# A change to a kernel

A Trainium2 kernel in Tile for eight cores. Each change is traced through the code before it is run; then its result is given, and at the end why.

## The inputs

From the reference program:

~~~python
D_MODEL = 2048
BATCH = 1
SEQ = 512
DEPTH = 1
MEM_LEN = 256
DA_HEADS = 4
DA_HEAD_DIM = 128
DA_V_DIM = 2 * DA_HEAD_DIM
RET_HEADS = 4
RET_QK_DIM = 128
RET_V_DIM = 256
MIX_WIDTH = DA_HEADS * DA_V_DIM + RET_HEADS * RET_V_DIM
COL_SIZES = (
    DA_HEADS * 2 * DA_HEAD_DIM,
    DA_HEADS * 2 * DA_HEAD_DIM,
    DA_HEADS * DA_V_DIM,
    RET_HEADS * RET_QK_DIM,
    RET_HEADS * RET_QK_DIM,
    RET_HEADS * RET_V_DIM,
    RET_HEADS * RET_V_DIM,
)
IN_COLS = sum(COL_SIZES)
XATTN_HEADS = 4
XATTN_HEAD_DIM = D_MODEL // XATTN_HEADS
D_FF = ((8 * D_MODEL + 3 * 256 - 1) // (3 * 256)) * 256
BLOCK = 128
CHUNK = 128
NORM_EPS = 1e-6
NEG_INF = -1e30
kernel_name = "hybrid_diffattn_retention_block"
_drawn_inputs = setup_float32
def setup_float32(seed: int = 0) -> dict:
    key = jax.random.key(0)
    ks = jax.random.split(key, 24)
    f32 = jnp.float32
    def w(k, shape, fan_in):
        return jax.random.normal(k, shape, f32) * fan_in ** -0.5
    def gain(k, shape):
        return 1.0 + 0.02 * jax.random.normal(k, shape, f32)
    return {
        "x": jax.random.normal(ks[0], (BATCH, SEQ, D_MODEL), f32),
        "mem": jax.random.normal(ks[1], (BATCH, MEM_LEN, D_MODEL), f32),
        "norm_mix_g": gain(ks[2], (DEPTH, D_MODEL)),
        "w_in": w(ks[3], (DEPTH, D_MODEL, IN_COLS), D_MODEL),
        "lambda_q1": 0.1 * jax.random.normal(ks[4], (DEPTH, DA_HEAD_DIM), f32),
        "lambda_k1": 0.1 * jax.random.normal(ks[5], (DEPTH, DA_HEAD_DIM), f32),
        "lambda_q2": 0.1 * jax.random.normal(ks[6], (DEPTH, DA_HEAD_DIM), f32),
        "lambda_k2": 0.1 * jax.random.normal(ks[7], (DEPTH, DA_HEAD_DIM), f32),
        "da_subln_g": gain(ks[8], (DEPTH, DA_V_DIM)),
        "w_o": w(ks[9], (DEPTH, MIX_WIDTH, D_MODEL), MIX_WIDTH),
        "norm_x_g": gain(ks[10], (DEPTH, D_MODEL)),
        "norm_mem_g": gain(ks[11], (DEPTH, D_MODEL)),
        "w_xq": w(ks[12], (DEPTH, D_MODEL, D_MODEL), D_MODEL),
        "w_xk": w(ks[13], (DEPTH, D_MODEL, D_MODEL), D_MODEL),
        "w_xv": w(ks[14], (DEPTH, D_MODEL, D_MODEL), D_MODEL),
        "w_xo": w(ks[15], (DEPTH, D_MODEL, D_MODEL), D_MODEL),
        "norm_ffn_g": gain(ks[16], (DEPTH, D_MODEL)),
        "w_gate": w(ks[17], (DEPTH, D_MODEL, D_FF), D_MODEL),
        "w_up": w(ks[18], (DEPTH, D_MODEL, D_FF), D_MODEL),
        "w_down": w(ks[19], (DEPTH, D_FF, D_MODEL), D_FF),
        "norm_f_g": gain(ks[20], (D_MODEL,)),
    }
def setup_float32(seed=0):
    import zlib
    import numpy as np
    out = dict(_drawn_inputs(seed))
    spreads = {}
    factors = {'lambda_q1': 6.996,
     'da_subln_g': 5.815,
     'norm_x_g': 8.0,
     'norm_mem_g': 8.0,
     'norm_ffn_g': 4.615,
     'norm_f_g': 2.872}
    for name, (base, spread) in spreads.items():
        noise = np.random.default_rng([zlib.crc32(name.encode()), seed]).standard_normal(out[name].shape)
        drawn = base * np.exp(spread * noise) if base else spread * noise
        out[name] = __import__('jax').numpy.asarray(drawn.astype(out[name].dtype))
    for name, factor in factors.items():
        out[name] = (out[name] * factor).astype(out[name].dtype)
    return out
def setup_inputs():
    return {k: jnp.asarray(v).astype(jnp.bfloat16) for k, v in setup_float32(0).items()}
~~~

## The kernel

This version passes the check below. Parts that the changes do not touch are left out, as marked.

~~~python
import math
import numpy as np
from concourse import mybir
import concourse.bass as bass
BF = mybir.dt.bfloat16
HF = mybir.dt.float16
F32 = mybir.dt.float32
I32 = mybir.dt.int32
ACT = mybir.ActivationFunctionType
ALU = mybir.AluOpType
AX = mybir.AxisListType
G8 = [list(range(8))]
# ... lines 13 to 51 left out
def kernel(tc, ins, outs):
    nc = tc.nc
    V, S, P, T, Q = nc.vector, nc.scalar, nc.gpsimd, nc.tensor, nc.sync
# ... lines 55 to 65 left out
    with tc.sbuf_pool(name="sb", bufs=1) as sp, tc.sbuf_pool(name="wk", bufs=2) as wp, \
# ... lines 67 to 69 left out
        def big():
            return pp.tile([128, 512], F32, name="pb", tag="b")
        def fbank():
            return pf.tile([128, 512], F32, name="pfb", tag="f")
        def small(shape, dt):
            return pq.tile(shape, dt, name="pss", tag="s")
        def collective(srcs, dsts, pats, stream=None):
            with tc.collective(replica_groups=G8, shared_outs=[d for d in dsts], sems=1, stream=stream) as cc:
                (r,) = cc.sems
                tot = 0
                for s, d, pat in zip(srcs, dsts, pats):
                    tot += cc.remote_dma_broadcast_einops(d, s, remote_sem=r, repeat=pat)
                cc.wait_inc(r, tot, acquire=[d for d in dsts])
# ... lines 83 to 86 left out
        gm = sp.tile([128, 2, 16], BF, name="gm")
# ... lines 88 to 101 left out
        idf, cst = idc[:, 0:128], idc[:, 128:136]
        load_x(0, 1)
        load_w(S, pid_a, 0, 1)
        Q.dma_start_transpose(out=gm[:, 0:1, :], in_=ins["norm_mix_g"][0].rearrange("(k p) -> k p", p=128))
# ... lines 106 to 114 left out
        for i, nm in enumerate(("lambda_q1", "lambda_k1", "lambda_q2", "lambda_k2")):
            P.dma_start(out=lamr[:, i, :], in_=ins[nm][0:1, :])
        P.dma_start(out=gsub[:], in_=ins["da_subln_g"][0].rearrange("(t p) -> p t", p=128))
        P.dma_start(out=gxb[:, 0:2], in_=ins["norm_x_g"][0].rearrange("(t p) -> p t", p=128))
        P.dma_start(out=gxb[:, 2:4], in_=ins["norm_ffn_g"][0].rearrange("(t p) -> p t", p=128))
        tabv = tab_d[bass.ds(pid * 128, 128), :]
        Q.dma_start(out=tab[:], in_=tabv[:, 0:1024])
        Q.dma_start(out=idc[:], in_=tabv[:, 1024:1160])
        memT = sp.tile([128, 16, 256], BF, name="memT", tag="G0")
        Q.dma_start_transpose(out=memT[:], in_=mem2d[:, :])
        Q.dma_start_transpose(out=gm[:, 1:2, :], in_=ins["norm_mem_g"][0].rearrange("(k p) -> k p", p=128))
        wvx = sp.tile([128, 16, 256], BF, name="wvx", tag="G1")
        Q.dma_start(out=wvx[:], in_=ins["w_xv"][0].rearrange("(k p) c -> p k c", p=128))
        wk = sp.tile([128, 16, 512], BF, name="wk", tag="D")
        wkv = ins["w_xk"][0].rearrange("(k p) c -> p k c", p=128)
        for a in (0, 8):
            Q.dma_start(out=wk[:, a:a + 8], in_=wkv[:, a:a + 8])
        WqT = sp.tile([128, 4, 2048], BF, name="WqT", tag="B")
        Q.dma_start_transpose(out=WqT[:], in_=ins["w_xq"][0])
        Q.dma_start_transpose(out=xoT[:], in_=x2d[:, bass.ds(pid * 256, 256)])
# ... lines 135 to 137 left out
        def bulk(out, in_, depth=3):
            d = Q.dma_start(out=out, in_=in_)
            if len(paced) >= depth:
                tc.add_manual_dep(d.ins, paced[-depth].ins.name, mybir.DependencyInfo(
                    mybir.DependencyClass.Sync, mybir.DependencyReason.DATA), reason="prefetch depth")
            paced.append(d)
        for dst, nm in ((wo, "w_o"), (wxo, "w_xo")):
            src = ins[nm][0].rearrange("(k p) c -> p k c", p=128)
            for a in (0, 8):
                bulk(dst[:, a:a + 8], src[:, a:a + 8])
        ones = sp.tile([128, 128], F32, name="ones")
        V.memset(ones[:], 1.0)
        mean1 = sp.tile([128, 1], BF, name="mean1")
        V.memset(mean1[:], 1.0 / 2048.0)
        gmf = sp.tile([128, 2, 16], F32, name="gmf")
        V.tensor_copy(gmf[:, 0, :], gm[:, 0, :])
        def rsqrt(out, ms, w):
            m = wp.tile([128, 4], F32, name="nm", tag="nm")
            t = wp.tile([128, 4], F32, name="nt", tag="nt")
            m, t = m[:, 0:w], t[:, 0:w]
            V.tensor_scalar(m, ms, -0.5, -0.5 * EPS, ALU.mult, ALU.add)
            yield
            V.tensor_scalar(out.bitcast(I32), m.bitcast(I32), -0.5, 519526879.0, ALU.mult, ALU.add)
            yield
            for _ in range(2):
                if w == 1:
                    V.tensor_scalar(t, out, out, m, ALU.mult, ALU.mult)
                else:
                    V.tensor_tensor(t, out, out, ALU.mult)
                    yield
                    V.tensor_tensor(t, t, m, ALU.mult)
                yield
                V.scalar_tensor_tensor(out, t, 1.5, out, ALU.add, ALU.mult)
                yield
        def run(*gens):
            gens = list(gens)
            while gens:
                for g in list(gens):
                    try:
                        next(g)
# ... lines 178 to 187 stand in the diff
        def square_group(src, width, a, n, col, first):
            sq = wp.tile([128, n, width], BF, name="sq", tag="rows", bufs=2)
            S.activation(sq[:], src[:, a:a + n, :], ACT.Square)
            m = n // 2
            while m > 1:
                V.tensor_tensor(sq[:, 0:m], sq[:, 0:m], sq[:, m:2 * m], ALU.add)
                m //= 2
            ac = acc[:, col, 0:width]
            if first:
                V.tensor_tensor(ac, sq[:, 0], sq[:, 1], ALU.add)
# ... lines 198 to 215 stand in the diff
            for s in range(4):
                T.matmul(pj[s][:], W[:, k, s * 128:(s + 1) * 128], xg[:, k, :], start=(k == 0), stop=(k == 15))
            for t in range(4):
                T.matmul(pj[4 + t // 2][:, (t % 2) * 256:(t % 2) * 256 + 256], xg[:, k, t * 128:(t + 1) * 128],
                         W[:, k, 512:768], start=(k == 0 and t % 2 == 0), stop=(k == 15), skip_group_check=True)
        scale_x(0)
        proj(0)
        scale_x(1)
        proj(1)
        for k in (2, 3):
            scale_x(k)
        for k in (2, 3):
            proj(k)
        for k in range(4, 8):
            scale_x(k)
        square_group(xT, 512, 0, 4, 0, True)
        for k in range(4, 8):
            proj(k)
        square_group(xT, 512, 4, 4, 0, False)
        for k in range(8, 16):
            scale_x(k)
        square_group(xT, 512, 8, 4, 0, False)
# ... lines 238 to 244 stand in the diff
        V.tensor_copy(gxf[:], gxb[:])
        gda = sp.tile([128, 2], F32, name="gda")
        V.tensor_scalar(gda[:], gsub[:], cst[:, 3:4], None, ALU.mult)
        ltmp = sp.tile([1, 2, 128], F32, name="ltmp")
        ldot = sp.tile([1, 4], F32, name="ldot")
        for i in range(2):
            V.tensor_tensor_reduce(out=ltmp[:, i, :], in0=lamr[:, 2 * i, :], in1=lamr[:, 2 * i + 1, :],
                                   scale=1.0, scalar=0.0, op0=ALU.mult, op1=ALU.add, accum_out=ldot[:, i:i + 1])
# ... lines 253 to 260 stand in the diff
        V.tensor_copy(coef[:, 0:1], cst[:, 0:1])
# ... lines 262 to 273 stand in the diff
        c01 = cv[:, 0:2, :]
        vv = cv[:, 2:4, :].rearrange("p a (b f) -> p (a b) f", b=2)
        Fg = sp.tile([128, 2, 512], F32, name="Fg", tag="T1")
# ... lines 277 to 283 stand in the diff
            yield
            V.tensor_tensor(k0t[:, h], pj[2][:, h], rbx[:, h], ALU.mult)
            yield
            V.scalar_tensor_tensor(q0[:, h], c01[:, 0, h], cst[:, 2:3], kr[:], ALU.mult, ALU.add)
            yield
            V.tensor_tensor(c01[:, 1, h], pj[1][:, h], rbx[:, h], ALU.mult)
            yield
        def values(hf):
            for t in range(2 * hf, 2 * hf + 2):
# ... lines 293 to 322 stand in the diff
                for k in range(16):
                    T.matmul(ps[:, 0:128], wk[:, k, c * 128:(c + 1) * 128], mg[:, k, bass.ds(jt, 128)],
                             start=(k == 0), stop=(k == 15))
                    if k % 8 == 7:
                        yield
                V.tensor_tensor(xkT[:, c, :], ps[:, 0:128], rbm[:, bass.ds(jv, 128)], ALU.mult)
        def fill_m():
            for g in range(4):
                ps = fbank()
                for d in range(4):
                    for c in range(4):
                        T.matmul(ps[:, d * 128:(d + 1) * 128], WqT[:, c, (g * 4 + d) * 128:(g * 4 + d + 1) * 128],
                                 xkT[:, c, :], start=(c == 0), stop=(c == 3))
                    if d % 2:
                        yield
                S.copy(M[:, g * 4:g * 4 + 4, :], ps[:].rearrange("p (d k) -> p d k", d=4))
        def fill_n():
            for h in range(4):
                for j in range(2):
                    ps = fbank()
                    for c in range(4):
                        T.matmul(ps[:, 0:256], xvall[:, 2 * h + c // 2, c % 2, j * 128:(j + 1) * 128],
                                 wxo[:, 4 * h + c, :], start=(c == 0), stop=(c == 3))
                    V.tensor_copy(N[:, 2 * h + j, :], ps[:, 0:256])
                    yield
        def chain(*gens):
            for g in gens:
                yield from g
        fillers = chain(fill_xv(), fill_xk(), fill_m(), fill_n())
        def fill(n):
            for _ in range(n):
                next(fillers, None)
        mixed = [sp.tile([128, 2, 256], HF, name="mixed%d" % i) for i in range(2)]
        mixall = [sp.tile([128, 8, 2, 256], HF, name="mixall%d" % i, tag="G%d" % (2 + i)) for i in range(2)]
        hs = [dict() for _ in range(4)]
        def score(i):
            n = (i + 1) * 128
            qs = slice(i * 128, (i + 1) * 128)
            d = hs[i]
            if i < 2:
                b = small([128, 2, 256], F32)
                d["s"] = [b[:, 0, 0:n], b[:, 1, 0:n]]
            else:
                d["s"] = [big()[:, 0:n], big()[:, 0:n]]
            T.matmul(d["s"][0], q0[:, qs], k0t[:, 0:n], start=True, stop=True)
            T.matmul(d["s"][1], c01[:, 1, qs], k1t[:, 0:n], start=True, stop=True)
        def soft(i):
            n = (i + 1) * 128
            u0 = 384 - i * 128
            d = hs[i]
            st = d["st"] = wp.tile([128, 8], F32, name="st", tag="st")
            d["e"] = []
            for c in range(2):
                bt = wp.tile([128, 512], F32, name="bt", tag="bt", bufs=3)
                V.tensor_tensor_reduce(out=bt[:, 0:n], in0=d["s"][c], in1=biasT[:, u0:u0 + n], scale=-1.0,
                                       scalar=3.0e38, op0=ALU.add, op1=ALU.min, accum_out=st[:, c:c + 1])
                e = wp.tile([128, 512], HF, name="e%d" % c, tag="e%d" % c)
                S.activation(e[:, 0:n], bt[:, 0:n], ACT.Exp, bias=st[:, c:c + 1], scale=-1.0,
# ... lines 381 to 407 stand in the diff
            d = hs[i]
# ... lines 409 to 472 stand in the diff
        x2 = sp.tile([128, 2, 512], F32, name="x2", tag="T1")
        x2b = sp.tile([128, 2, 512], BF, name="x2b", tag="T5")
        def hilo(pl, o, ms, n):
            V.tensor_copy(pl[:, o:o + n], ms)
            V.tensor_tensor(pl[:, o + n:o + 2 * n], ms, pl[:, o:o + n], ALU.subtract)
        def residual(hf, banks, res, xt, gcol, name, dt):
            ts = slice(hf * 256, hf * 256 + 256)
            pl = wp.tile([128, 516], dt, name="pl" + name, tag="pl")
            sq = wp.tile([128, 2, 256], BF, name="sq" + name, tag="rows", bufs=2)
            for c in range(2):
                V.tensor_tensor(xt[:, c, ts], banks[c], res[:, c, ts], ALU.add)
                S.activation(sq[:, c, :], xt[:, c, ts], ACT.Square)
                V.tensor_scalar(pl[:, c * 256:(c + 1) * 256], xt[:, c, ts], gxf[:, gcol + c:gcol + c + 1], None, ALU.mult)
            ps = small([128, 2], F32)
            for t in range(2):
                for c in range(2):
                    T.matmul(ps[:, t:t + 1], sq[:, c, t * 128:(t + 1) * 128], mean1[:], start=(c == 0), stop=(c == 1))
            hilo(pl, 512, ps[:], 2)
            return pl
        def half_stats(every, name):
            ms = wp.tile([128, 2], F32, name="hss" + name, tag="hss")
            V.tensor_reduce(ms[:], every[:, :, 512:516].rearrange("p r (h t) -> p t r h", h=2), AX.XY, ALU.add)
            r = sp.tile([128, 2], F32, name="hr" + name)
            run(rsqrt(r[:], ms[:], 2))
            return r
        x1all = [sp.tile([128, 8, 516], HF, name="x1all%d" % i, tag=("D" if i == 0 else "G0")) for i in range(2)]
        PTall = [sp.tile([128, 8, 256], HF, name="PTall%d" % i, tag="T%d" % (2 + i)) for i in range(2)]
        x2all = [sp.tile([128, 8, 516], BF, name="x2all%d" % i, tag=("G2" if i == 0 else "G0")) for i in range(2)]
        def out_proj(hf):
            banks = [big(), big()]
            for c in range(2):
                for k in range(16):
                    T.matmul(banks[c][:, 0:256], wo[:, k, c * 128:(c + 1) * 128], mixall[hf][:, k // 2, k % 2, :],
                             start=(k == 0), stop=(k == 15))
            pl = residual(hf, [b[:, 0:256] for b in banks], xoT, x1, 0, "a", HF)
            collective([pl[:]], [x1all[hf][:]], ["R p f -> S p R f"], stream=hf)
        cs = [dict() for _ in range(2)]
        def cross_scores(hf):
            d = cs[hf]
            ps = big()[:, 0:256].rearrange("p (t k) -> p t k", t=2)
            for t in range(2):
                for k in range(16):
                    T.matmul(ps[:, t, :], x1all[hf][:, k // 2, (k % 2) * 256 + t * 128:(k % 2) * 256 + t * 128 + 128],
                             M[:, k, :], start=(k == 0), stop=(k == 15))
            r1 = half_stats(x1all[hf], "a%d" % hf)
# ... lines 518 to 521 left out
            nm = sp.tile([128, 2], F32, name="nm%d" % hf)
            V.tensor_reduce(nm[:], ps, AX.X, ALU.max)
            V.tensor_tensor(sm[:, 0, :], nm[:], rs[:, 1, :], ALU.mult)
            E = d["E"] = wp.tile([128, 2, 128], F32, name="E%d" % hf, tag="f1k", bufs=4)
            for t in range(2):
                S.activation(E[:, t, :], ps[:, t, :], ACT.Exp, bias=sm[:, 0, t:t + 1], scale=rs[:, 0, t:t + 1],
                             accum_out=sm[:, 1, t:t + 1])
            d["all"] = sp.tile([128, 8, 4], F32, name="small_all%d" % hf)
            collective([sm[:].rearrange("p a t -> p (a t)")], [d["all"][:]], ["R p f -> S p R f"], stream=hf)
        def cross_merge(hf):
            d = cs[hf]
            pr = sp.tile([128, 2, 4], F32, name="pr%d" % hf)
            V.tensor_copy(pr[:], d["all"][:, bass.ds(pairv, 2), :])
            mn = sp.tile([128, 2], F32, name="mn%d" % hf)
            V.tensor_tensor(mn[:], pr[:, 0, 0:2], pr[:, 1, 0:2], ALU.min)
            dm = sp.tile([128, 3, 2], F32, name="dm%d" % hf)
            for j in range(2):
                V.tensor_tensor(dm[:, j, :], mn[:], pr[:, j, 0:2], ALU.subtract)
            V.tensor_tensor(dm[:, 2, :], mn[:], d["sm"][:, 0, :], ALU.subtract)
            em = sp.tile([128, 3, 2], F32, name="em%d" % hf)
            S.activation(em[:], dm[:], ACT.Exp)
            V.tensor_tensor(em[:, 0:2, :], em[:, 0:2, :], pr[:, :, 2:4], ALU.mult)
            V.tensor_tensor(em[:, 0, :], em[:, 0, :], em[:, 1, :], ALU.add)
            V.reciprocal(em[:, 0, :], em[:, 0, :])
            V.tensor_tensor(em[:, 2, :], em[:, 2, :], em[:, 0, :], ALU.mult)
            Pn = sp.tile([128, 2, 128], HF, name="Pn%d" % hf)
            pt = small([128, 2, 128], HF)
            for t in range(2):
                V.tensor_scalar(Pn[:, t, :], d["E"][:, t, :], em[:, 2, t:t + 1], None, ALU.mult)
                T.transpose(pt[:, t, :], Pn[:, t, :], idh[:])
            PT = sp.tile([128, 2, 128], HF, name="PT%d" % hf)
            V.tensor_copy(PT[:], pt[:])
            collective([PT[:].rearrange("p t f -> p (t f)")], [PTall[hf][:]], ["R p f -> S p R f"], stream=hf)
        def cross_out(hf):
            ts = slice(hf * 256, hf * 256 + 256)
            banks = [big(), big()]
            for c in range(2):
                for k in range(8):
                    T.matmul(banks[c][:, 0:256], N[:, k, c * 128:(c + 1) * 128], PTall[hf][:, k, :],
                             start=(k == 0), stop=(k == 7))
            pl = residual(hf, [b[:, 0:256] for b in banks], x1, x2, 2, "b", BF)
# ... lines 563 to 576 stand in the diff
        cross_out(1)
        wdA = sp.tile([128, 32, 256], BF, name="wdA", tag="B")
        wdB = sp.tile([128, 12, 256], BF, name="wdB", tag="G1")
        def wd(k):
            return wdA[:, k, :] if k < 32 else wdB[:, k - 32, :]
        wdv = ins["w_down"][0].rearrange("(r q) c -> r q c", q=704)
# ... lines 583 to 596 stand in the diff
        hall = [[haD[:, 0], haD[:, 1], hC[:, 0:2048].rearrange("p (r c f) -> p r c f", r=8, c=1)],
                [hC[:, 4096:8192].rearrange("p (r c f) -> p r c f", r=8, c=2), hG[:],
                 hC[:, 2048:4096].rearrange("p (r c f) -> p r c f", r=8, c=1)]]
        hst = [sp.tile([64, 8, 256], BF, name="hst%d" % i, tag="G3") for i in range(2)]
        hpkt = sp.tile([128, 2, 4, 256], BF, name="hpkt", tag="N")
        rb2t = sp.tile([128, 2, 256], F32, name="rb2t", tag="QK")
        hpk = [hpkt[:, 0], hpkt[:, 1]]
# ... lines 604 to 650 stand in the diff
            tq = slice(t * 128, (t + 1) * 128)
            ps = big()
            for r in range(8):
                for c in range(5):
                    lhs = hall[hf][c // 2][:, r, c % 2, tq]
                    T.matmul(ps[:, 0:256], lhs, wd(r * 5 + c), start=(r == 0 and c == 0), stop=False)
            for c in range(2):
                T.matmul(ps[:, c * 128:(c + 1) * 128], x2b[:, c, tt * 128:(tt + 1) * 128], idh[:],
                         start=False, stop=False, skip_group_check=True)
# ... lines 660 to 666 stand in the diff
            hilo(pl, 256, fs[:], 1)
            x3[tt] = wp.tile([128, 8, 258], BF, name="x3", tag="rows", bufs=2)
            collective([pl[:]], [x3[tt][:]], ["R p f -> S p R f"], stream=t)
        def store(tt):
            ss = wp.tile([128, 2], F32, name="fss", tag="fss")
            V.tensor_reduce(ss[:, 0:1], x3[tt][:, :, 256:258], AX.XY, ALU.add)
            run(rsqrt(ss[:, 1:2], ss[:, 0:1], 1))
            ot = sp.tile([128, 8, 256], BF, name="ot", tag="T0")
            dst = outs[0][0][tt * 128:(tt + 1) * 128, :].rearrange("p (r f) -> p r f", r=8)
            for a in (0, 4):
# ... lines 677 to 682 stand in the diff
        store(1)
        down(3)
        store(2)
        store(3)
~~~

## The check

Each version is built for the chip and then run in the instruction-level simulator with its race detector on. The run must end, and the outputs must be finite and agree with the reference within bounds. A version can fail by a data race, a semaphore race, a deadlock, NaN or inf, wrong values, a read of memory that it has not written, or a refusal by the build. The simulator fills memory that was never written with NaN and refuses most reads of bytes that still belong to an earlier tile. Tile gives a tile its slot at its first write; tiles of one tag take their slots in the order in which the code first writes them, while other ready work may be reordered; a deadlock over slots is found when the kernel is built. The race detector takes semaphore waits and drains, with what follows from them, as order. Queue order serves between TensorE's matmuls and transposes, except in the row-tile case below; on another engine it does not order a compute instruction's write after an earlier compute instruction's read, whatever the distance. It also counts as data races, when nothing orders them, two engines on one PSUM bank and 32-partition quadrant, reads included; two matmuls from different row tiles of one tiling mode into one bank and quadrant; and two Pool instructions in which different Q7 cores both read or both write the same 16 partitions, the cores being counted from each operand's start partition. A wait on an engine's compute instruction covers its earlier compute instructions. Most reads of SBUF or PSUM bytes last written under another tensor's name are refused, padding included.

## Change 1, to the kernel above

~~~diff
--- before.py
+++ after.py
@@ -178,10 +178,11 @@
                     except StopIteration:
                         gens.remove(g)
         def bcast(out, r, n, bank):
+            dg = wp.tile([128, 4, 128], F32, name="dg", tag="bt", bufs=3)
+            V.tensor_tensor(dg[:, 0:n], idf.unsqueeze(1).to_broadcast([128, n, 128]),
+                            r.unsqueeze(2).to_broadcast([128, n, 128]), ALU.mult)
             for t in range(n):
-                dg = wp.tile([128, 128], F32, name="dg", tag="f1k", bufs=4)
-                S.activation(dg[:], idf, ACT.Copy, scale=r[:, t:t + 1])
-                T.matmul(bank[:, t * 128:(t + 1) * 128], ones[:], dg[:], start=True, stop=True)
+                T.matmul(bank[:, t * 128:(t + 1) * 128], ones[:], dg[:, t], start=True, stop=True)
             S.copy(out, bank)
         pj = [big() for _ in range(4)] + [fbank() for _ in range(2)]
         acc = sp.tile([128, 2, 512], F32, name="acc", tag="T0")
@@ -198,18 +199,19 @@
             else:
                 V.tensor_tensor(ac, ac, sq[:, 0], ALU.add)
                 V.tensor_tensor(ac, ac, sq[:, 1], ALU.add)
-        def token_rms(width, col, name):
+        def token_mean(width, col):
             n = width // 128
             ps = small([128, n], F32)
             for t in range(n):
                 T.matmul(ps[:, t:t + 1], acc[:, col, t * 128:(t + 1) * 128], ones[:, 0:1], start=True, stop=True)
+            return ps
+        def token_rms(ps, width, name):
+            n = width // 128
             ms = sp.tile([128, n], F32, name="ms" + name)
             V.tensor_scalar(ms[:], ps[:], 1.0 / 2048.0, None, ALU.mult)
             r = sp.tile([128, n], F32, name="r" + name)
             run(rsqrt(r[:], ms[:], n))
-            rb = sp.tile([128, width], F32, name="rb" + name, tag=("T5" if width == 512 else "rbm"))
-            bcast(rb[:], r, n, small([128, width], F32)[:])
-            return r, rb
+            return r
         def scale_x(k):
             V.tensor_scalar(xg[:, k, :], xT[:, k, :], gmf[:, 0, k:k + 1], None, ALU.mult)
         def proj(k):
@@ -238,7 +240,8 @@
         for k in range(8, 12):
             proj(k)
         square_group(xT, 512, 12, 4, 0, False)
-        rx, rbx = token_rms(512, 0, "x")
+        proj(12)
+        rx = token_rms(token_mean(512, 0), 512, "x")
         idh = sp.tile([128, 128], HF, name="idh")
         V.tensor_copy(idh[:], idf)
         gxf = sp.tile([128, 4], F32, name="gxf")
@@ -253,8 +256,7 @@
         S.activation(ldot[:, 2:4], ldot[:, 0:2], ACT.Exp)
         lam1 = sp.tile([1, 1], F32, name="lam1")
         V.scalar_tensor_tensor(lam1[:], ldot[:, 2:3], LAM_INIT, ldot[:, 3:4], ALU.add, ALU.subtract)
-        for k in range(12, 14):
-            proj(k)
+        proj(13)
         lps = small([128, 1], F32)
         T.matmul(lps[:], ones[0:1, :], lam1[:], start=True, stop=True)
         coef = sp.tile([128, 2], F32, name="coef")
@@ -262,12 +264,15 @@
         V.tensor_scalar(coef[:, 1:2], lps[:], cst[:, 4:5], None, ALU.mult)
         for k in range(14, 16):
             proj(k)
+        rbx = sp.tile([128, 512], F32, name="rbx", tag="T5")
+        bcast(rbx[:], rx, 4, small([128, 512], F32)[:])
         mg = memT[:].bitcast(HF)
-        V.tensor_copy(gmf[:, 1, :], gm[:, 1, :])
+        P.tensor_copy(gmf[:, 1, :], gm[:, 1, :])
+        msq = [wp.tile([128, 8, 256], BF, name="msq%d" % g, tag="rows", bufs=2) for g in range(2)]
         for g in range(2):
-            square_group(memT, 256, g * 8, 8, 1, g == 0)
+            P.tensor_tensor(msq[g][:], memT[:, g * 8:g * 8 + 8, :], memT[:, g * 8:g * 8 + 8, :], ALU.mult)
             for k in range(g * 8, g * 8 + 8):
-                V.tensor_scalar(mg[:, k, :], memT[:, k, :], gmf[:, 1, k:k + 1], None, ALU.mult)
+                P.tensor_scalar(mg[:, k, :], memT[:, k, :], gmf[:, 1, k:k + 1], None, ALU.mult)
         qk = sp.tile([128, 3, 512], HF, name="qk", tag="QK")
         q0, k0t, k1t = qk[:, 0], qk[:, 1], qk[:, 2]
         cv = sp.tile([128, 4, 512], HF, name="cv", tag="T3")
@@ -277,7 +282,7 @@
         def evacuate(hf):
             h = slice(hf * 256, hf * 256 + 256)
             V.scalar_tensor_tensor(k1t[:, h], pj[3][:, h], 128 ** -0.5, rbx[:, h], ALU.mult, ALU.mult)
-            kr = wp.tile([128, 256], HF, name="kr", tag="kr", bufs=1)
+            kr = wp.tile([128, 256], HF, name="kr", tag="on")
             S.activation(kr[:], k1t[:, h], ACT.Copy, scale=cst[:, 1:2])
             yield
             V.tensor_tensor(c01[:, 0, h], pj[0][:, h], rbx[:, h], ALU.mult)
@@ -293,30 +298,45 @@
                 S.activation(vv[:, t, :], pj[4 + t // 2][:, (t % 2) * 256:(t % 2) * 256 + 256], ACT.Copy,
                              scale=rx[:, t:t + 1])
                 yield
-        def gates(hf):
+        ths = [None, None]
+        def gate_tanh(hf):
+            th = ths[hf] = wp.tile([128, 2, 256], HF, name="th", tag="th", bufs=1)
+            S.activation(th[:], c01[:, :, hf * 256:hf * 256 + 256], ACT.Tanh, scale=0.5)
+        def gate_mul(hf):
             h = slice(hf * 256, hf * 256 + 256)
-            th = wp.tile([128, 2, 256], HF, name="th", tag="th", bufs=1)
-            S.activation(th[:], c01[:, :, h], ACT.Tanh, scale=0.5)
-            yield
-            V.scalar_tensor_tensor(th[:], th[:], 1.0, c01[:, :, h], ALU.add, ALU.mult)
-            yield
-            for c in range(2):
-                S.activation(Fg[:, c, h], th[:, c, :], ACT.Identity, scale=cst[:, 5:6], bias=gda[:, c:c + 1])
-                yield
+            V.scalar_tensor_tensor(ths[hf][:], ths[hf][:], 1.0, c01[:, :, h], ALU.add, ALU.mult)
+            for c in range(2):
+                S.activation(Fg[:, c, h], ths[hf][:, c, :], ACT.Identity, scale=cst[:, 5:6], bias=gda[:, c:c + 1])
         xvT = sp.tile([128, 2, 256], BF, name="xvT")
         xvall = sp.tile([128, 8, 2, 256], BF, name="xvall", tag="G1")
         xkT = sp.tile([128, 4, 128], HF, name="xkT")
         M = sp.tile([128, 16, 128], HF, name="M", tag="M")
         N = sp.tile([128, 8, 256], BF, name="N", tag="N")
-        rbm = None
+        rbm = sp.tile([128, 256], F32, name="rbm")
+        def fill_rm():
+            ps = small([128, 2], F32)
+            for g in range(2):
+                for k in range(8):
+                    for t in range(2):
+                        T.matmul(ps[:, t:t + 1], msq[g][:, k, t * 128:(t + 1) * 128], mean1[:],
+                                 start=(g == 0 and k == 0 and t == 0), stop=(g == 1 and k == 7), skip_group_check=True)
+                yield
+            rm = sp.tile([128, 2], F32, name="rm")
+            msm = sp.tile([128, 2], F32, name="msm")
+            V.tensor_copy(msm[:], ps[:])
+            run(rsqrt(rm[:], msm[:], 2))
+            bcast(rbm[:], rm, 2, small([128, 256], F32)[:])
+            yield
         def fill_xv():
-            for c in range(2):
-                ps = fbank()
+            banks = [fbank(), fbank()]
+            for c in range(2):
                 for k in range(16):
-                    T.matmul(ps[:, 0:256], wvx[:, k, c * 128:(c + 1) * 128], mg[:, k, :], start=(k == 0), stop=(k == 15))
+                    T.matmul(banks[c][:, 0:256], wvx[:, k, c * 128:(c + 1) * 128], mg[:, k, :], start=(k == 0), stop=(k == 15))
                     if k % 4 == 3:
                         yield
-                V.tensor_tensor(xvT[:, c, :], ps[:, 0:256], rbm[:], ALU.mult)
+            yield from fill_rm()
+            for c in range(2):
+                V.tensor_tensor(xvT[:, c, :], banks[c][:, 0:256], rbm[:], ALU.mult)
         def fill_xk():
             for c in range(4):
                 ps = fbank()
@@ -381,27 +401,28 @@
                              accum_out=st[:, 4 + c:5 + c])
                 d["e"].append(e)
                 yield
-            td = d["td"] = wp.tile([128, 512], F32, name="td", tag="bt", bufs=3)
+            td = d["td"] = wp.tile([128, 512], HF, name="td", tag="A")
             V.tensor_tensor(td[:, 0:n], d["s"][0], decT[:, u0:u0 + n], ALU.mult)
             yield
         def combine(i):
-            n = (i + 1) * 128
             d = hs[i]
-            st, td = d["st"], d["td"]
+            st = d["st"]
             V.reciprocal(st[:, 6:8], st[:, 4:6])
             yield
             V.tensor_tensor(st[:, 6:8], st[:, 6:8], coef[:], ALU.mult)
             yield
-            V.scalar_tensor_tensor(td[:, 0:n], d["e"][1][:, 0:n], st[:, 7:8], td[:, 0:n], ALU.mult, ALU.add)
-            yield
-            A = d["A"] = wp.tile([128, 512], HF, name="A", tag="A")
-            V.scalar_tensor_tensor(A[:, 0:n], d["e"][0][:, 0:n], st[:, 6:7], td[:, 0:n], ALU.mult, ALU.add)
-            yield
+            dg = d["dg"] = wp.tile([128, 2, 128], HF, name="dgh", tag="dgh")
+            for c in range(2):
+                V.tensor_scalar(dg[:, c], idh[:], st[:, 6 + c:7 + c], None, ALU.mult)
+                yield
         def flip(i):
             d = hs[i]
-            pt = d["pt"] = small([128, 4, 128], HF)
+            pt = small([128, 4, 128], F32)
             for b in range(i + 1):
-                T.transpose(pt[:, b, :], d["A"][:, b * 128:(b + 1) * 128], idh[:])
+                bs = slice(b * 128, (b + 1) * 128)
+                T.matmul(pt[:, b, :], d["td"][:, bs], idh[:], start=True, stop=False)
+                for c in range(2):
+                    T.matmul(pt[:, b, :], d["e"][c][:, bs], d["dg"][:, c], start=False, stop=(c == 1))
             AT = d["AT"] = wp.tile([128, 4, 128], HF, name="AT", tag="AT")
             S.copy(AT[:, 0:i + 1, :], pt[:, 0:i + 1, :])
         def weigh(i):
@@ -409,64 +430,75 @@
             op = d["op"] = big()
             for b in range(i + 1):
                 T.matmul(op[:, 0:256], d["AT"][:, b, :], vv[:, b, :], start=(b == 0), stop=(b == i))
-            jk = wp.tile([128, 256], BF, name="jk", tag="jk")
+            jk = wp.tile([128, 256], BF, name="jk", tag="jk", bufs=1)
             d["so"] = wp.tile([128, 2], F32, name="so", tag="so")
             S.activation(jk[:], op[:, 0:256], ACT.Square, scale=1.0 / 16.0, accum_out=d["so"][:, 0:1])
         def normal(i):
             so = hs[i]["so"]
             return rsqrt(so[:, 1:2], so[:, 0:1], 1)
-        def finish(i):
+        def finish_on(i):
             d = hs[i]
-            on = wp.tile([128, 256], HF, name="on", tag="on")
+            on = d["on"] = wp.tile([128, 256], HF, name="on", tag="on")
             S.activation(on[:], d["op"][:, 0:256], ACT.Copy, scale=d["so"][:, 1:2])
+        def finish_mix(i):
+            on = hs[i]["on"]
             pm = small([128, 2, 128], HF)
             for c in range(2):
                 T.transpose(pm[:, c, :], on[:, c * 128:(c + 1) * 128], idh[:])
             V.tensor_tensor(mixed[i // 2][:, :, (i % 2) * 128:(i % 2) * 128 + 128], pm[:],
                             Fg[:, :, i * 128:(i + 1) * 128], ALU.mult)
+        def heads_out(hf):
+            collective([mixed[hf][:]], [mixall[hf][:]], ["R p c f -> S p R c f"], stream=hf)
         run(evacuate(0), values(0))
         score(0)
         score(1)
-        run(soft(0), gates(0))
-        run(combine(0), soft(1), evacuate(1))
-        rm, rbm = token_rms(256, 1, "m")
+        run(soft(0))
+        gate_tanh(0)
+        run(soft(1), combine(0))
         flip(0)
-        run(combine(1), values(1))
-        fill(1)
+        run(evacuate(1))
         score(2)
-        fill(1)
+        run(combine(1))
         weigh(0)
         flip(1)
-        run(normal(0), soft(2), gates(1))
-        fill(1)
-        finish(0)
+        run(values(1))
+        run(soft(2), normal(0))
+        finish_on(0)
         weigh(1)
         score(3)
+        run(combine(2))
+        gate_mul(0)
+        fill(1)
+        finish_mix(0)
+        run(soft(3), normal(1))
+        flip(2)
+        finish_on(1)
+        gate_tanh(1)
+        weigh(2)
+        fill(1)
+        run(combine(3), normal(2))
+        finish_mix(1)
+        heads_out(0)
+        flip(3)
+        gate_mul(1)
+        finish_on(2)
+        fill(1)
+        weigh(3)
+        finish_mix(2)
+        fill(1)
+        run(normal(3))
+        finish_on(3)
         fill(2)
-        run(combine(2), normal(1), soft(3))
-        finish(1)
-        collective([mixed[0][:]], [mixall[0][:]], ["R p c f -> S p R c f"], stream=0)
-        flip(2)
-        fill(2)
-        weigh(2)
-        run(normal(2), combine(3))
-        fill(2)
-        flip(3)
-        finish(2)
-        fill(2)
-        weigh(3)
-        run(normal(3))
-        fill(3)
-        finish(3)
-        collective([mixed[1][:]], [mixall[1][:]], ["R p c f -> S p R c f"], stream=1)
-        fill(6)
+        finish_mix(3)
+        heads_out(1)
+        fill(12)
         collective([xvT[:]], [xvall[:]], ["R p c f -> S p R c f"])
         wgt = sp.tile([128, 16, 704], BF, name="wgt", tag="A")
         wup = sp.tile([128, 16, 704], BF, name="wup", tag="U")
         wgu = [wgt, wup]
-        for a in range(0, 16, 4):
+        for a in range(0, 16, 2):
             for i, nm in enumerate(("w_gate", "w_up")):
-                bulk(wgu[i][:, a:a + 4, :], ins[nm][0].rearrange("(k p) c -> p k c", p=128)[:, a:a + 4, :])
+                bulk(wgu[i][:, a:a + 2, :], ins[nm][0].rearrange("(k p) c -> p k c", p=128)[:, a:a + 2, :])
         gfb = sp.tile([128, 256], BF, name="gfb")
         Q.dma_start(out=gfb[:], in_=ins["norm_f_g"][:].partition_broadcast(128))
         x1 = sp.tile([128, 2, 512], F32, name="x1", tag="T0")
@@ -563,14 +595,14 @@
             collective([pl[:]], [x2all[hf][:]], ["R p f -> S p R f"], stream=hf)
             V.tensor_copy(x2b[:, :, ts], x2[:, :, ts])
         out_proj(0)
-        fill(4)
+        fill(2)
         out_proj(1)
-        fill(2)
+        fill(6)
         cross_scores(0)
         fill(4)
+        cross_merge(0)
         cross_scores(1)
         fill(4)
-        cross_merge(0)
         cross_merge(1)
         fill(20)
         cross_out(0)
@@ -583,14 +615,14 @@
         for r in range(8):
             src = wdv[r, 0:640, :].rearrange("(t p) c -> p t c", p=128)
             if r < 6:
-                Q.dma_start(out=wdA[:, r * 5:r * 5 + 5, :], in_=src)
+                bulk(out=wdA[:, r * 5:r * 5 + 5, :], in_=src)
             elif r == 6:
-                Q.dma_start(out=wdA[:, 30:32, :], in_=src[:, 0:2, :])
-                Q.dma_start(out=wdB[:, 0:3, :], in_=src[:, 2:5, :])
+                bulk(out=wdA[:, 30:32, :], in_=src[:, 0:2, :])
+                bulk(out=wdB[:, 0:3, :], in_=src[:, 2:5, :])
             else:
-                Q.dma_start(out=wdB[:, 3:8, :], in_=src)
+                bulk(out=wdB[:, 3:8, :], in_=src)
         for r in range(8):
-            Q.dma_start(out=wdB[(r % 2) * 64:(r % 2) * 64 + 64, 8 + r // 2, :], in_=wdv[r, 640:704, :])
+            bulk(out=wdB[(r % 2) * 64:(r % 2) * 64 + 64, 8 + r // 2, :], in_=wdv[r, 640:704, :])
         haD = sp.tile([128, 2, 8, 2, 256], BF, name="haD", tag="D")
         hC = sp.tile([128, 8192], BF, name="hC", tag="C")
         hG = sp.tile([128, 8, 2, 256], BF, name="hG", tag="G2")
@@ -604,47 +636,52 @@
         wgx = sp.tile([128, 16, 128], BF, name="wgx", tag="M")
         for i in range(2):
             P.tensor_copy(wgx[:, :, i * 64:(i + 1) * 64], wgu[i][:, :, 640:704])
-        for hf in range(2):
-            r2 = half_stats(x2all[hf], "b%d" % hf)
+        hid = [[wp.tile([128, 2, 256], BF, name="hid0", tag="hid", bufs=3), wp.tile([128, 2, 256], BF, name="hid1", tag="hid", bufs=3),
+                wp.tile([128, 1, 256], BF, name="hidc", tag="hidc")] for _ in range(2)]
+        hid2 = [wp.tile([64, 256], BF, name="hid2", tag="hid2") for _ in range(2)]
+        def row_norm(hf):
+            bcast(rb2t[:, hf], half_stats(x2all[hf], "b%d" % hf), 2, small([128, 256], F32)[:])
+        def xk(hf, k):
+            return x2all[hf][:, k // 2, (k % 2) * 256:(k % 2) * 256 + 256]
+        def swiglu(pg, pu, rg, ru, n, dst):
+            gs = wp.tile([n, 256], F32, name="gs", tag="f1k", bufs=4)
+            us = wp.tile([n, 256], F32, name="us", tag="f1k", bufs=4)
+            sg = wp.tile([n, 256], F32, name="sg", tag="f1k", bufs=4)
+            V.tensor_tensor(gs[:], pg, rg, ALU.mult)
+            S.activation(sg[:], gs[:], ACT.Tanh, scale=0.5)
+            V.scalar_tensor_tensor(us[:], pu, 0.5, ru, ALU.mult, ALU.mult)
+            V.scalar_tensor_tensor(sg[:], sg[:], 1.0, gs[:], ALU.add, ALU.mult)
+            V.tensor_tensor(dst, sg[:], us[:], ALU.mult)
+        def hidden(hf, t):
+            banks = [big(), big()]
+            for i in range(2):
+                for k in range(16):
+                    T.matmul(banks[i][:, 0:256], wgu[i][:, k, t * 128:(t + 1) * 128], xk(hf, k), start=(k == 0), stop=(k == 15))
+            if hf == 0 and t == 0:
+                row_norm(0)
+            if hf == 0 and t == 3:
+                row_norm(1)
             rb2 = rb2t[:, hf]
-            bcast(rb2, r2, 2, small([128, 256], F32)[:])
-            hid = [wp.tile([128, 2, 256], BF, name="hid0", tag="hid", bufs=3), wp.tile([128, 2, 256], BF, name="hid1", tag="hid", bufs=3),
-                   wp.tile([128, 1, 256], BF, name="hidc", tag="hidc")]
-            hid2 = wp.tile([64, 256], BF, name="hid2", tag="hid2")
-            def xk(k):
-                return x2all[hf][:, k // 2, (k % 2) * 256:(k % 2) * 256 + 256]
-            for t in range(5):
-                pg, pu = big(), big()
-                for k in range(16):
-                    T.matmul(pg[:, 0:256], wgu[0][:, k, t * 128:(t + 1) * 128], xk(k), start=(k == 0), stop=(k == 15))
-                for k in range(16):
-                    T.matmul(pu[:, 0:256], wgu[1][:, k, t * 128:(t + 1) * 128], xk(k), start=(k == 0), stop=(k == 15))
-                gs = wp.tile([128, 256], F32, name="gs", tag="f1k", bufs=4)
-                us = wp.tile([128, 256], F32, name="us", tag="f1k", bufs=4)
-                V.tensor_tensor(gs[:], pg[:, 0:256], rb2, ALU.mult)
-                V.scalar_tensor_tensor(us[:], pu[:, 0:256], 0.5, rb2, ALU.mult, ALU.mult)
-                sg = wp.tile([128, 256], F32, name="sg", tag="f1k", bufs=4)
-                S.activation(sg[:], gs[:], ACT.Tanh, scale=0.5)
-                V.scalar_tensor_tensor(sg[:], sg[:], 1.0, gs[:], ALU.add, ALU.mult)
-                dst = hid[t // 2][:, t % 2, :]
-                V.tensor_tensor(dst, sg[:], us[:], ALU.mult)
-                if t == 1 or t == 3:
-                    collective([hid[t // 2][:]], [hall[hf][t // 2]], ["R p c f -> S p R c f"])
+            swiglu(banks[0][:, 0:256], banks[1][:, 0:256], rb2, rb2, 128, hid[hf][t // 2][:, t % 2, :])
+            if t == 1 or t == 3:
+                collective([hid[hf][t // 2][:]], [hall[hf][t // 2]], ["R p c f -> S p R c f"])
+        def hidden_last(hf):
             ph = big()
             for k in range(16):
-                T.matmul(ph[:, 0:256], wgx[:, k, :], xk(k), start=(k == 0), stop=(k == 15))
-            gs = wp.tile([64, 256], F32, name="gs2", tag="f1k", bufs=4)
-            us = wp.tile([64, 256], F32, name="us2", tag="f1k", bufs=4)
-            V.tensor_tensor(gs[:], ph[0:64, 0:256], rb2[0:64, :], ALU.mult)
-            V.scalar_tensor_tensor(us[:], ph[64:128, 0:256], 0.5, rb2[64:128, :], ALU.mult, ALU.mult)
-            sg = wp.tile([64, 256], F32, name="sg2", tag="f1k", bufs=4)
-            S.activation(sg[:], gs[:], ACT.Tanh, scale=0.5)
-            V.scalar_tensor_tensor(gs[:], sg[:], 1.0, gs[:], ALU.add, ALU.mult)
-            V.tensor_tensor(hid2[:], gs[:], us[:], ALU.mult)
-            collective([hid[2][:], hid2[:]], [hall[hf][2], hst[hf][:]], ["R p c f -> S p R c f", "R p f -> S p R f"])
+                T.matmul(ph[:, 0:256], wgx[:, k, :], xk(hf, k), start=(k == 0), stop=(k == 15))
+            rb2 = rb2t[:, hf]
+            swiglu(ph[0:64, 0:256], ph[64:128, 0:256], rb2[0:64, :], rb2[64:128, :], 64, hid2[hf][:])
+            collective([hid[hf][2][:], hid2[hf][:]], [hall[hf][2], hst[hf][:]], ["R p c f -> S p R c f", "R p f -> S p R f"])
+        def repack(hf):
             for e in range(2):
-                V.tensor_copy(hpk[hf][e * 64:(e + 1) * 64],
-                              hst[hf][:].rearrange("p (i e) f -> p i e f", e=2)[:, :, e, :])
+                S.copy(hpk[hf][e * 64:(e + 1) * 64],
+                       hst[hf][:].rearrange("p (i e) f -> p i e f", e=2)[:, :, e, :])
+        for hf in range(2):
+            for t in range(5):
+                hidden(hf, t)
+                if hf == 1 and t == 1:
+                    repack(0)
+            hidden_last(hf)
         x3 = [None] * 4
         def down(tt):
             hf, t = tt // 2, tt % 2
@@ -660,7 +697,7 @@
             for i in range(4):
                 T.matmul(ps[:, 0:256], hpk[hf][:, i, tq], wd(40 + i), start=False, stop=(i == 3))
             pl = wp.tile([128, 258], BF, name="plf", tag="plf")
-            jk = wp.tile([128, 256], BF, name="jkf", tag="jk")
+            jk = wp.tile([128, 256], BF, name="jkf", tag="jk", bufs=1)
             fs = wp.tile([128, 1], F32, name="fs", tag="fs")
             S.activation(jk[:], ps[:, 0:256], ACT.Square, scale=2048 ** -0.5, accum_out=fs[:])
             V.tensor_tensor(pl[:, 0:256], ps[:, 0:256], gfb[:], ALU.mult)
@@ -677,6 +714,7 @@
                 V.tensor_scalar(ot[:, a:a + 4], x3[tt][:, a:a + 4, 0:256], ss[:, 1:2], None, ALU.mult)
                 Q.dma_start(out=dst[:, a:a + 4], in_=ot[:, a:a + 4])
         down(0)
+        repack(1)
         down(1)
         store(0)
         down(2)
~~~

### Trace

1. Hunks, in order.
- `bcast`: one Vector multiply fills `dg` (tag `bt`, 2 KiB) for n blocks, replacing n Scalar copies.
- `token_rms` is split into `token_mean` and `token_rms`; `rbx` is now broadcast later, tag `T5`.
- `proj(12)` and `proj(13)` move.
- The memory squares and gain scaling move to Pool: `msq[0..1]` (tag `rows`), in-place `mg`.
- `kr` takes tag `on`.
- `gates` becomes `gate_tanh` and `gate_mul`; `fill_rm` is new inside `fill_xv`, which now holds two `fbank` tiles.
- `td` becomes fp16 under tag `A`; `combine` makes diagonals `dgh`; `flip` accumulates three matmuls per block in PSUM.
- The head schedule and its `fill(n)` counts change; `wgt`/`wup` load in halved pieces.
- The `fill` counts around `out_proj` and `cross_scores` change; `cross_merge(0)` moves up.
- `w_down` loads go through `bulk`.
- The SwiGLU section is split into functions; `repack` moves to Scalar; `jk` gets one buffer.

2. `bcast`. With n=4, `dg[:, t]` is identity times r[:, t], and `ones.T @ dg[:, t]` puts r of token j in column j on all partitions. The operands are fp32 in SBUF starting at partition 0, which Vector may read. `r.unsqueeze(2)` is called on a tile and not on a slice of one; the printed lines do not show that method either way. The values agree with the old per-block form.

3. Pool work. `P.tensor_tensor(msq[g][:], memT[...], memT[...])` stands before the eight in-place `P.tensor_scalar` calls of the same g, so squares see unscaled data. Does Pool touch PSUM? No, all operands are SBUF. All start at partition 0, so each Q7 core keeps to its own 16 partitions. The write after the read is a dependency on one tile, which Tile tracks.

4. `fill_rm` accumulation. `start` is set only at g=0, k=0, t=0. The Trainium skill's PSUM page says that `first_mm` clears the bits of the whole 2 KiB bank over the quadrants written, here all four. Column 1 at t=1 therefore finds its bit clear and overwrites; later matmuls add in both columns. Sixteen k-tiles times 1/2048 give the mean over 2048 features. Sound.

5. `flip`. For block b: `td.T @ idh`, then `e[c].T @ diag(st[6+c])`, giving entry [key, query] = td + e0·st6 + e1·st7, which is the old `A` transposed. Does `start=True` for b=1 harm b=0? It clears bits only, and group b=0 has already ended with its third matmul; data stay. `pt` is 4·128·4 = 2048 bytes, one bank. Closed by the loop's order.

6. Slots in the head schedule. Tags `A`, `e0`, `e1`, `dgh` have two slots each. Tiles 0 and 1 are last read in `flip(0)` and `flip(1)`, which precede `run(soft(2), ...)` and `run(combine(2))`. Tiles 2 and 3 then take the two slots. `score(2)` needs two of the `b` banks; `run(evacuate(1))` now stands before it, so the `pj[0..3]` reads are done by then. `fill_xv` takes its two `f` banks at the first `fill(1)`, after `run(values(1))` read `pj[5]`. No slot waits on a later instruction.

7. Space. `dgh` adds 2 × 512 = 1024 bytes; the removed `kr` slot (512) and the second `jk` slot (512) give back 1024. `td` took no new size in tag `A`. Growth is nil in these terms.

8. The filler count, since `fill_rm` adds yields and `fill(n)` counts changed. Yields per generator:
- `fill_xv`: `k % 4 == 3` over two c gives 8; `fill_rm` yields twice in the g loop and once at its end, 3. Sum 11.
- `fill_xk`: `k % 8 == 7`, two per c, four c: 8. Running sum 19.
- `fill_m`: `if d % 2: yield`, two per g, four g: 8. Running sum 27.
- `fill_n`: 8.

The copy `S.copy(M[:, g * 4:g * 4 + 4, :], ...)` of g=3 stands after the yield at d=3, so it is issued only by call 28 of `next`.

9. Calls made. Head schedule: `fill(1)` after `gate_mul(0)`, after `weigh(2)`, after `finish_on(2)`, after `finish_mix(2)`; then `fill(2)` and `fill(12)`: 1+1+1+1+2+12 = 18. Is `xvT` complete for its collective? It is written in call 12, so yes. Then `out_proj(0)`, `fill(2)`, `out_proj(1)`, `fill(6)`: 18+2+6 = 26 when `cross_scores(0)` is traced.

10. Where call 26 stops: 26 − 19 = 7, the seventh yield of `fill_m`, which is g=3, d=1. Blocks g=0, 1, 2 have been copied, so `M[:, 0:12, :]` is written. `M[:, 12:16, :]` is not; its d=2, 3 matmuls and its copy come in the `fill(4)` after `cross_scores(0)`.

11. Is the old count consistent with this reading? Before: 1+1+1+2+2+2+2+3+6 = 20, plus 4 and 2 gives 26, against 8+8+8 = 24 yields, so M was finished by call 25. The three yields of `fill_rm` raise the need to 28 while the total stays at 26. The disagreement is real.

12. Consequence. `cross_scores(0)` runs `T.matmul(ps[:, t, :], x1all..., M[:, k, :], ...)` for k = 0..15. For k=12 to 15 no earlier instruction in code order writes those bytes under the name `M`. Tile derives dependencies in traced order, so it gives that read no producer; the later `S.copy` becomes a write after this read. Could reordering rescue it? The later copy is made to wait for the read, so it cannot come first. Every core runs the same code, so this happens on each.

13. Remaining places. `fill_n` runs in later calls; N needs 35 yields and a 36th call, and 26+4+4+20 = 54 precede `cross_out(0)`. `hst[0]` and `hst[1]` share tag `G3`, and `repack(0)` at hf=1, t=1 precedes the collective of `hidden_last(1)`. `hid` has four tiles for three slots; the fourth is first written after the first's collective in order. `swiglu` for 64 rows writes `us` at partition 0 from partitions 64–127 of both inputs, which share a quadrant start. These close.

14. Weighing. The certain fault on every schedule is the read of `M[:, 12:16, :]` in `cross_scores(0)`. If those bytes carry no earlier tile they hold the simulator's NaN fill; if another tile's, the read is refused. Either way it is a read of memory not written under that name, before any NaN could reach an output. A refusal at the build over `r.unsqueeze` is possible but not shown. The forecast is a failure by an unwritten read.

Verdict before the run: it reads memory that it has not written, or goes out of bounds (chance of passing: 4 in 100).

### Result

The version read memory that it had not written, or went out of bounds.

~~~text
concourse.bass_interp.WorkerFailure: Worker process crashed during simulation: 1 (exit code 1), 3 (exit code 1), 4 (exit code 1), 5 (exit code 1), 6 (exit code 1), 8 (exit code 1)
Worker 1 raised RuntimeError: Attempt to read data for sbuf tensor M_432 (id: 50) accessed memory that's uninitialized
(The other workers' errors are in this exception's `raised`, and on stderr.)
~~~

## Trying a fix

Steps 8 to 12 found it: `M_432` in worker 1's RuntimeError is the tile `M`, whose `M[:, 12:16, :]` is copied in call 28 while 26 calls precede `cross_scores(0)`. Two more calls in `fill(12)` supply it and restore 20 calls before `out_proj(0)`.

~~~diff
--- before.py
+++ after.py
@@ -492,5 +492,5 @@
         finish_mix(3)
         heads_out(1)
-        fill(12)
+        fill(14)
         collective([xvT[:]], [xvall[:]], ["R p c f -> S p R c f"])
         wgt = sp.tile([128, 16, 704], BF, name="wgt", tag="A")
~~~

The calls become 20, 22 and 28, so the last `S.copy` into `M` precedes `cross_scores(0)`. `wk` is last read in call 19, now ahead of `x1all[0]`, which shares tag `D`. Call 28 also starts `fill_n`, whose `xvall` is already collected. No tile or byte is added. The risk is a later fault that the stopped run hid, in the fp16 `td` or the split SwiGLU section. Chance of passing: 77 in 100.

The patched version passed the check.

The pass confirms that two more calls complete `M`. The patch cures the fault, though the patched version was not run on a chip. No part of the change is lost; the end of `fill_xk` and the start of `fill_m` are now traced before the `xvT` collective instead of after `out_proj(0)`. The count has no slack: call 28 is the last before `cross_scores(0)`. The pass does not show whether the order of `wk` and `x1all[0]` needed restoring.

## Why change 1 failed

Rule, from the code: call n of `next(fillers, None)` stops at yield n, so work that stands after a yield needs the following call. Before the change, `M` was complete at call 25 of the 26 made before `cross_scores(0)`. The three yields of `fill_rm` used up that slack of one call.

A chip would be harmed (not run): by the code, k = 12 to 15 would multiply leftover bytes into the scores.

The trace in hindsight. The forecast was right, by the right cause. Steps 8 to 10 decided it. These three statements are false. Step 1 says that `proj(13)` moves: it keeps its place, and only `proj(12)` moves. Step 6 says that `fill_xv` takes its two `f` banks at the first `fill(1)`: a slot is taken at the first write, and `banks[1]` is first written in call 5, in the later `fill(2)`; the order that step 6 needs holds all the same. Step 13: "N needs 35 yields and a 36th call". In `fill_n` the copy stands before its yield, so the last part of N is issued by call 35; the 54 calls of the failing version and the 56 of the patched version both cover it. The doubt over `r.unsqueeze` in steps 2 and 14 is settled: the program was built and reached the simulator. Step 14's alternative is settled too: the message calls the bytes uninitialized, and in the code no earlier tile has tag `M`. Step 6 rested on bank counts in left-out lines.

To carry over. When a change adds yields to a chain of filler generators that is advanced by fixed counts, recount yields against calls before each consumer, and note whether the last write stands before or after its yield.
